# A change to a kernel

A Trainium2 kernel in raw Bass. Each change is traced through the code before it is run; then its result is given, and at the end why.

## The inputs

From the reference program:

~~~python
D_MODEL = 1024
BATCH = 1
SEQ = 256
DEPTH = 2
CONV_WIDTH = D_MODEL // 2
CONV_HEADS = 8
CONV_K = 3
POOL_WIDTH = D_MODEL // 2
POOL_WINDOWS = (2, 4, 8, 16)
POOL_GROUPS = len(POOL_WINDOWS)
POOL_GROUP_DIM = POOL_WIDTH // POOL_GROUPS
MIX_WIDTH = CONV_WIDTH + POOL_WIDTH
IN_COLS = 4 * CONV_WIDTH + 2 * POOL_WIDTH
NORM_EPS = 1e-6
N_MIXERS = 4
HEAD_DIM = 64
Q_BLOCK = 128
D_FF = 2816
EPS = 1e-6
NEG = -1e30
FORCE = 1e9
NSA_HQ = 16
NSA_HKV = 4
CMP_BLOCK = 32
CMP_STRIDE = 16
CMP_HIDDEN = 256
SEL_BLOCK = 64
SEL_TOPK = 16
NSA_WINDOW = 512
NSA_IN = NSA_HQ * HEAD_DIM + 6 * NSA_HKV * HEAD_DIM + 3 * NSA_HQ
DIFF_H = 8
DIFF_IN = 3 * DIFF_H * 2 * HEAD_DIM
GDN_H = 8
GDN_DK = 128
GDN_DV = 128
GDN_CONV = 4
GDN_CHUNK = 64
GDN_QKV = GDN_H * (2 * GDN_DK + GDN_DV)
GDN_IN = GDN_QKV + 2 * GDN_H + GDN_H * GDN_DV
SWA_HQ = 16
SWA_HKV = 4
SWA_WINDOW = 128
SWA_IN = (SWA_HQ + 2 * SWA_HKV) * HEAD_DIM
f32 = jnp.float32
_drawn_inputs = setup_inputs
def setup_inputs(seed=0):
    out = dict(first_inputs(seed))
    for name, value in second_inputs(seed + 1).items():
        if name != "x":
            out[name + "_2"] = value
    return out
def setup_inputs(seed=0):
    import zlib
    import numpy as np
    out = dict(_drawn_inputs(seed))
    spreads = {}
    factors = {'g_post': 2.785,
     'ffn1_norm_2': 5.364,
     'mix_norm_2': 3.338,
     'ffn2_norm_2': 6.351,
     'nsa_q_norm_2': 8.0,
     'nsa_k_norm_2': 8.0,
     'nsa_cmp_pos_2': 8.0,
     'diff_q_norm_2': 5.885,
     'diff_k_norm_2': 7.162,
     'diff_subln_2': 7.621}
    for name, (base, spread) in spreads.items():
        noise = np.random.default_rng([zlib.crc32(name.encode()), seed]).standard_normal(out[name].shape)
        drawn = base * np.exp(spread * noise) if base else spread * noise
        out[name] = __import__('jax').numpy.asarray(drawn.astype(out[name].dtype))
    for name, factor in factors.items():
        out[name] = (out[name] * factor).astype(out[name].dtype)
    return out
~~~

## The kernel

This version passes the check below. Parts that the changes do not touch are left out, as marked.

~~~python
import math
from contextlib import ExitStack
import concourse.bass as bass
from concourse import mybir
from concourse.alu_op_type import AluOpType as ALU
F32 = mybir.dt.float32
F32R = mybir.dt.float32r
I32 = mybir.dt.int32
ACT = mybir.ActivationFunctionType
AX = mybir.AxisListType
P = 128
T = 256
TT = T // P
D = 1024
KD = D // P
# ... lines 16 to 28 left out
NCMP = T // 16 - 1
# ... lines 30 to 52 left out
NSA_ORDER = [6, 8, 0, 10, 7, 1, 9, 4, 2, 5, 3]
N_NSA_SQ = 1 + HKV
ENTRY_FFN = {0: 0, 1: 2, 2: 3, 3: 5}
ENTRY_NSA, ENTRY_DIFF = 1, 4
OUT_BLK, OUT_NSA, OUT_DIFF = (0, 1), 3, 6
OUT_FFN = {0: 2, 1: 4, 2: 5, 3: 7}
class Tally:
    def __init__(self, sem):
        self.sem, self.n, self.it, self.per = sem, 0, None, 0
    def add(self, ins):
        ins.then_inc(self.sem, 1)
        self.n += 1
        return self.n
    def value(self, n):
        return n if self.it is None else n + self.it * self.per
def stream_items():
    items = [("w", "row", kt) for kt in range(KD)]
    cols = [("w", "in1", 0, c) for c, _ in COLS1]
# ... lines 71 to 78 stand in the diff
        if n in GATE_CHUNKS:
            items.append(side.pop(0))
    items += [("w", "out1", 1, c) for c in OUT1_ORDER]
    def ffn(q):
        got = []
        for j in range(NPAIR):
            got += [("w", "fin", q, j, 0), ("w", "fin", q, j, 1)]
            if j:
                got.append(("w", "fout", q, j - 1))
        return got + [("w", "fout", q, NPAIR - 1)]
    items += ffn(0)
    items += [("w", "nsa", c) for c in NSA_ORDER[:10]]
    items += [("w", "cmp", 0, half) for half in range(2)]
    items += [("w", "nsa", NSA_ORDER[10])]
    items += [("w", "cmp", 1, half) for half in range(2)]
    items += [("w", "nsao", c) for c in range(4)]
    items += ffn(1) + ffn(2)
    items += [("w", "diff", c) for c in DIFF_ORDER]
    items += [("w", "diffo", c) for c in range(4)]
    items += ffn(3)
    return items
def two_blocks_kernel(nc, a, out):
    ctx = ExitStack()
    with ctx:
        def sb(name, shape, dt=F32):
            return ctx.enter_context(nc.sbuf_tensor(name, shape, dt))
        def sem(name):
            return ctx.enter_context(nc.semaphore(name))
        x = sb("x", [P, TT, D])
        xn = sb("xn", [P, TT, D])
# ... lines 109 to 143 left out
        rs = sb("rs", [P, 64])
# ... lines 145 to 150 left out
        diag = xn[:, 0, :]
# ... lines 152 to 157 left out
        xT = region[:, 3072:5120].rearrange("p (k t) -> p k t", t=T)
# ... lines 159 to 168 left out
        rdiag = xn[:, 0, 0:T]
        rsB = xn[:, 1, 0:T]
# ... lines 171 to 175 left out
        cmpR = xn[:, 0, 512:992].rearrange("p (m n) -> p m n", m=CMP_TILES)
# ... lines 177 to 200 left out
        acc = ctx.enter_context(nc.psum_tensor("acc", [P, 8, 512], F32))
# ... lines 202 to 215 left out
        ada_ready = sem("ada_ready")
# ... lines 217 to 221 left out
        ss_ready = sem("ss_ready")
        rs_ready = sem("rs_ready")
        xn_ready = sem("xn_ready")
        x_half = sem("x_half")
        x_turned = sem("x_turned")
        hg_ready = sem("hg_ready")
        hT_hi_ready = sem("hT_hi_ready")
        hT_ready = sem("hT_ready")
        rsB_ps = sem("rsB_ps")
        scaled = sem("scaled")
        part_ready = sem("part_ready")
        turned = sem("turned")
        feat_hi = sem("feat_hi")
        feat_ready = sem("feat_ready")
        proj_ready = sem("proj_ready")
        win_ready = sem("win_ready")
        early_landed = sem("early_landed")
# ... lines 239 to 245 stand in the diff
        pair_sums = sem("pair_sums")
        pair_ps = sem("pair_ps")
        pair_ready = sem("pair_ready")
        rows_done = sem("rows_done")
        u_ps = sem("u_ps")
        u_ready = sem("u_ready")
        z_ready = sem("z_ready")
        y_ready = sem("y_ready")
        y_high = sem("y_high")
        gate_col_ready = sem("gate_col_ready")
        gdiag_ready = sem("gdiag_ready")
        tap_ready = sem("tap_ready")
        mixed_ps = sem("mixed_ps")
        y_ps = sem("y_ps")
        silu_ready = sem("silu_ready")
        gated = sem("gated")
        sg_turned = sem("sg_turned")
# ... lines 263 to 312 left out
        items = stream_items()
        w_raw = [r for r, it in enumerate(items) if it[0] == "w"]
        w_at = {items[r][1:]: w for w, r in enumerate(w_raw)}
# ... lines 316 to 322 left out
        def source(item):
            if item[0] == "ada":
                return a["w_ada"][item[1]][item[2] * P:(item[2] + 1) * P, 0:2 * D].rearrange("(k p) n -> p k n", p=P)
            if item[0] == "gate":
# ... lines 327 to 366 left out
        def turn_bank(v, tt, hf):
            return v[:, 4 * hf:4 * hf + 4, tt * P:(tt + 1) * P]
# ... lines 369 to 376 left out
        def _(sp):
            def load(r):
                if r >= RAW:
                    sp.wait_ge(raw_done, r - RAW + 1)
                src = source(items[r])
# ... lines 382 to 409 left out
            while r < len(items):
                if items[r][1] == "fin":
                    ffn_loads(items[r][2], r)
# ... lines 413 to 427 left out
        def _(pool):
# ... lines 429 to 439 left out
            def inverse_col(n, at):
                pool.wait_ge(ss_ready, n + 1)
                step(nc.gpsimd.tensor_scalar(ms[:, at:at + 1], stat[:, at:at + 1], EPS, None, ALU.add))
                nc.gpsimd.tensor_tensor(rs[:, at:at + 1], ms[:, at:at + 1], power[:, 0:1], ALU.pow).then_inc(rs_ready, 1)
            def inverse_halves(n, at):
# ... lines 445 to 447 left out
                nc.gpsimd.tensor_tensor(rs[:, at:at + 1], ms[:, at:at + 1], power[:, 0:1], ALU.pow).then_inc(rs_ready, 1)
# ... lines 449 to 451 left out
            def inverse_x(e):
                for tt in range(TT):
# ... lines 454 to 461 left out
                    pool.sem_inc(rs_ready, 1)
# ... lines 463 to 540 left out
            def inverse_qk(hp):
# ... lines 542 to 544 left out
                nc.gpsimd.tensor_tensor(rs[:, at], ms[:, 0:16], power[:, 0:16], ALU.pow).then_inc(qrs_ready, 1)
            def inverse_heads(n, at):
# ... lines 547 to 549 left out
                nc.gpsimd.tensor_tensor(rs[:, at], ms[:, 0:w], power[:, 0:w], ALU.pow).then_inc(qrs_ready, 1)
            def inverse_cmpk():
# ... lines 552 to 554 left out
                nc.gpsimd.tensor_tensor(rs[r, 48:49], ms[r, 32:33], power[r, 0:1], ALU.pow).then_inc(cmpk_rs, 1)
            def inverse_o(hp):
# ... lines 557 to 560 left out
                nc.gpsimd.tensor_tensor(rs[:, at], ms[:, m], power[:, 0:4], ALU.pow).then_inc(ors_ready, 1)
# ... lines 562 to 612 left out
        def q_square(h):
            if h < 3:
                return xn[:, 1, 512:1024].rearrange("p (t n) -> p t n", t=TT)
            return xn[:, :, 768:1024]
# ... lines 617 to 619 left out
        def _(act):
# ... lines 621 to 629 left out
            def split_hi(w, it=0, n=CH):
# ... lines 631 to 634 left out
                nc.scalar.activation(whi[:, w % SPL, 0:n], raw[:, r % RAW, 0:n], ACT.Copy).then_inc(hi_ready, 1)
            def split_to(w):
                while split_at[0] <= min(w, NW - 1):
                    split_hi(split_at[0], n=size(items[w_raw[split_at[0]]]))
                    split_at[0] += 1
            def sumsq_block(tt):
                act.wait_ge(x_ready, tt + 1)
                step(nc.scalar.activation(scratch[:, tt * D:(tt + 1) * D], x[:, tt, :], ACT.Square,
                                          scale=D ** -0.5, accum_out=stat[:, tt:tt + 1]))
                act.sem_inc(ss_ready, 1)
            def sumsq_tile(e, tt):
                act.wait_ge(x_ready, 2 * (e + 1) + tt + 1)
                step(nc.scalar.activation(scratch[:, tt * D:(tt + 1) * D], x[:, tt, :], ACT.Square,
                                          scale=D ** -0.5, accum_out=stat[:, tt:tt + 1]))
                act.sem_inc(ss_ready, 1)
            def entry_hi(e, tt):
                for hf in range(2):
                    act.wait_ge(hg_ready, 4 * e + 2 * tt + hf + 1)
                    nc.scalar.activation(turn_bank(hT_hi, tt, hf), turn_bank(h1, tt, hf), ACT.Copy)\
# ... lines 654 to 660 left out
            def to_features(l, tt=None, hf=None):
                b = turn_base(l, 1)
                for kt in range(KD) if hf is None else range(4 * hf, 4 * hf + 4):
                    if kt % 4 == 0:
                        act.wait_ge(turned, 4 + 2 * tt + kt // 4 + 1)
# ... lines 666 to 671 left out
                    nc.scalar.activation(dst, src, ACT.Identity, bias=shift1[:, l, kt:kt + 1],
                                         scale=gain1[:, l, kt:kt + 1]).then_inc(feat_hi, 1)
            def ffn(q):
# ... lines 675 to 678 left out
                def part_a(j, it=0):
                    act.wait_ge(chunk_used, it * 6 + (w0 + pair_at(j) + 1))
                    act.wait_ge(gated, it * 2 + (NPAIR * q + j))
                    nc.scalar.activation(silu_a[:, j % 2, :].rearrange("p (f t) -> p f t", t=T),
                                         acc[:, 0:2, T:2 * T], ACT.Copy).then_inc(part_ready, 1)
                def part_b(j, it=0):
                    act.wait_ge(chunk_used, it * 6 + (w0 + pair_at(j) + 2))
                    act.wait_ge(s_ready, it * 2 + (8 + NPAIR * q + j))
                    nc.scalar.activation(sact.rearrange("p (f t) -> p f t", t=T), acc[:, 2:4, T:2 * T], ACT.Copy)\
                      .then_inc(part_ready, 1)
                def silu_tokens():
                    act.wait_ge(chunk_used, w0 + 1)
                    act.wait_ge(rs_ready, 8 + 2 * ENTRY_FFN[q] + TT)
                    if q:
                        act.wait_ge(gated, NPAIR * q)
                    for tt in range(TT):
                        step(nc.scalar.activation(silu_a[:, 0, tt * T:(tt + 1) * T], acc[:, 0, tt * T:(tt + 1) * T],
                                                  ACT.Silu, scale=rsx[:, tt:tt + 1]))
                    act.sem_inc(scaled, 1)
                    act.sem_inc(silu_ready, 1)
                def high_tokens():
                    act.wait_ge(sg_turned, q + 1)
                    nc.scalar.activation(sT_hi[:, 0:2, :], acc[:, 6, :].rearrange("p (k t) -> p k t", t=T), ACT.Copy)\
# ... lines 702 to 727 left out
            def high_y(l, k):
                act.wait_ge(y_ready, 4 * l + (k // 2 - 1 if k >= 4 else 3 + k // 2))
                nc.scalar.activation(sT_hi[:, k:k + 2, :], y1[:, k:k + 2, :], ACT.Copy).then_inc(y_high, 1)
            def evict(n, w, dst, func=ACT.Copy):
                act.wait_ge(chunk_used, w + 1)
                nc.scalar.activation(dst, acc[:, n % 4, :], func).then_inc(proj_ready, 1)
            def evict_tokens(l, c, w):
                act.wait_ge(chunk_used, w + 1)
                b = pair_bank(l, c)
                nc.scalar.activation(p0[:, :, c * T:(c + 1) * T], acc[:, b:b + 2, 0:T], ACT.Copy).then_inc(proj_ready, 1)
            def evict_scaled(n, w, dst, width, e, banks=4):
                act.wait_ge(chunk_used, w + 1)
                if n == 0:
                    act.wait_ge(rs_ready, 8 + 2 * e + TT)
                for tt in range(TT):
                    ins = nc.scalar.activation(dst[:, tt], acc[:, n % banks, tt * T:tt * T + width], ACT.Copy,
                                               scale=rsx[:, tt:tt + 1])
                ins.then_inc(proj_ready, 1)
            act.wait_ge(c_ps, 1)
            nc.scalar.activation(cact[:, :], acc[:, 7, 0:KD], ACT.Silu).then_inc(cact_ready, 1)
            nc.scalar.activation(lam_s[:, 7:8], acc[:, 7, 0:1], ACT.Copy).then_inc(silu_ready, 1)
            def square_x(tt):
                step(nc.scalar.activation(scratch[:, tt * D:(tt + 1) * D], x[:, tt, :], ACT.Square,
                                          scale=D ** -0.5, accum_out=stat[:, tt:tt + 1]))
                act.sem_inc(ss_ready, 1)
# ... lines 753 to 760 stand in the diff
                    kt = 2 * f + k
                    step(nc.scalar.activation(h_pair[:, f % 2, k, :], xT[:, kt, :], ACT.Identity,
                                              bias=shift1[:, 0, kt:kt + 1], scale=gain1[:, 0, kt:kt + 1]))
                    nc.scalar.activation(hT_hi[:, kt, :], h_pair[:, f % 2, k, :], ACT.Copy).then_inc(feat_hi, 1)
            def evict_row_gates(at, b):
                act.wait_ge(rows_done, 2 + b)
                nc.scalar.activation(proj[:, at * 512:(at + 1) * 512], acc[:, b, :], ACT.Silu).then_inc(proj_ready, 1)
            def evict_cols(n, bank):
                c = COLS1[n][0]
                act.wait_ge(chunk_used, w_at[("in1", 0, c)] + 1)
                nc.scalar.activation(proj[:, c * 512:(c + 1) * 512], acc[:, bank, :], ACT.Copy).then_inc(proj_ready, 1)
            def pool_rows(l):
                act.wait_ge(u_ps, l + 1)
                for tt in range(TT):
                    nc.scalar.activation(pooled[:, 2 * tt:2 * tt + 2, :],
                                         acc[:, 4 + tt, :].rearrange("p (g t) -> p g t", t=T),
                                         ACT.Copy).then_inc(u_ready, 1)
            def taps(l):
                act.wait_ge(z_ready, l + 1)
                tap = A_CONV + 12 * l + 8
                for g in range(4):
                    nc.scalar.activation(v1[:, g, :], z1[:, g, :], ACT.Copy,
                                         scale=colA[:, tap + g:tap + g + 1]).then_inc(tap_ready, 1)
            def gate_diag(l):
                act.wait_ge(gate_col_ready, l + 1)
                for kt in range(KD):
                    ins = nc.scalar.activation(diag[:, kt * P:(kt + 1) * P], ident[:, :], ACT.Copy,
                                               scale=gate_col[:, kt:kt + 1])
                ins.then_inc(gdiag_ready, 1)
            def gate_row_out(l):
                act.wait_ge(gate_ps, l + 1)
                nc.scalar.activation(gate_row[:, :], acc[:, 4:6, :].rearrange("p b n -> p (b n)"), ACT.Copy)\
                  .then_inc(gate_sb, 1)
# ... lines 794 to 805 stand in the diff
            features(1)
            split_to(2)
            split_to(3)
            features(2)
            split_to(4)
            split_to(5)
            features(3)
            b0 = w_at[("in1", 0, COLS1[0][0])]
            split_to(b0)
            act.wait_ge(rows_done, 1)
            nc.scalar.activation(p0[:, :, :], acc[:, 4:6, :], ACT.Copy).then_inc(proj_ready, 2)
            split_to(b0 + 1)
            for c, b in ROW_GATES:
                evict_row_gates(c, b)
            split_to(b0 + 2)
            evict_cols(0, 7)
            pool_rows(0)
            split_to(b0 + 3)
# ... lines 824 to 831 stand in the diff
            split_to(b0 + 6)
            taps(0)
            evict_cols(4, 2)
            gate_row_out(0)
            split_to(b0 + 7)
            evict_cols(5, 3)
            for l in range(2):
                if l:
                    act.wait_ge(diag_ready, 3)
                    to_features(l, 0, 0)
                    sumsq_block(1)
                    to_features(l, 0, 1)
                    to_features(l, 1, 0)
                    to_features(l, 1, 1)
                for n, c in enumerate(IN1_ORDER):
                    if l == 0:
                        break
                    w = w_at[("in1", l, c)]
# ... lines 850 to 853 left out
                    func = ACT.Silu if c in (6, 7, 10, 11) else ACT.Copy
# ... lines 855 to 861 left out
                    if n == 7:
                        gate_diag(l)
# ... lines 864 to 870 left out
                for tt in range(TT):
# ... lines 872 to 874 left out
                    step(nc.scalar.activation(scratch[:, tt * D:(tt + 1) * D],
                                              acc[:, 4 + 2 * tt:6 + 2 * tt, :].rearrange("p b n -> p (b n)"),
                                              ACT.Square, scale=D ** -0.5, accum_out=stat[:, 2 + tt:3 + tt]))
# ... lines 878 to 885 left out
            def square_y(tt, nh):
                bank_complete(act, 1, 2 * tt + nh)
                at = 2 + tt + 2 * nh
                step(nc.scalar.activation(scratch[:, tt * D + nh * 512:tt * D + (nh + 1) * 512],
                                          acc[:, 4 + 2 * tt + nh, :], ACT.Square, scale=D ** -0.5,
# ... lines 891 to 908 left out
            def gate_rows():
                act.wait_ge(chunk_used, w_at[("nsa", 10)] + 1)
                nc.scalar.activation(gatesT, acc[0:NGATE, 1, 0:T], ACT.Copy).then_inc(gates_rows, 1)
            def evict_gates():
                act.wait_ge(gates_turned, 1)
                for tt in range(TT):
                    ins = nc.scalar.activation(pj[:, tt, NSA_IN - NGATE:NSA_IN],
                                               acc[:, 1, T + tt * NGATE:T + (tt + 1) * NGATE], ACT.Copy,
                                               scale=rsx[:, tt:tt + 1])
                ins.then_inc(proj_ready, 1)
            def square_k():
                act.wait_ge(proj_ready, 24 + 2)
                src = pj[:, :, 1536:2560].rearrange("p t (b n) -> p t b n", b=2)[:, :, :, 0:256]
                nc.scalar.activation(xn[:, :, 512:1024].rearrange("p t (b n) -> p t b n", b=2), src, ACT.Square)\
# ... lines 923 to 929 left out
            def evict_nsa_q(h):
                act.wait_ge(q_turned, h + 1)
                nc.scalar.activation(qT[:, 2 * h:2 * h + 2, :], pair_view(acc[:, 4, :]), ACT.Copy, scale=gq[:, 0:1])\
# ... lines 933 to 945 left out
            def copy_nsa(p):
# ... lines 947 to 951 left out
                if s[0] == "cmp":
                    nc.scalar.activation(pT[0:8 * NCMP, p % 2, 0:P], acc[0:8 * NCMP, b, 0:P], ACT.Copy)\
                      .then_inc(pT_act, 1)
                else:
                    n = 4 * nk(s)
                    nc.scalar.activation(pT[:, p % 2, 0:n],
                                         acc[:, b:b + 2, :].rearrange("p b n -> p (b n)")[:, 0:n], ACT.Copy)\
# ... lines 959 to 963 left out
            def copy_gelu(kv):
                act.wait_ge(g_turned, kv + 1)
                nc.scalar.activation(cmp_g[:, kv].rearrange("p c n -> p (c n)"),
                                     acc[:, 1 if kv else 4, 0:2 * HKV * NCMP], ACT.Copy).then_inc(g_sb, 1)
            def nsa_o_hi(c):
                act.wait_ge(o_turned, c + 1)
                nc.scalar.activation(sT_hi[:, 2 * c:2 * c + 2, :], pair_view(acc[:, nsa_o_bank(c), :]), ACT.Copy)\
                  .then_inc(oT_hi, 1)
            def gates_exp():
                act.wait_ge(proj_ready, 24 + 4)
                nc.scalar.activation(gates[:, :, :], pj[:, :, NSA_IN - NGATE:NSA_IN], ACT.Exp, scale=-1.0)\
# ... lines 975 to 980 left out
            def copy_kblk():
                act.wait_ge(kcn_ps, 1)
                act.wait_ge(bias_ready, 1)
                for e in range(2):
                    half = slice(e * DH, (e + 1) * DH)
                    nc.scalar.activation(kblk[half, :, e * NCMP:(e + 1) * NCMP],
                                         acc[half, 4, 384:384 + HKV * NCMP].rearrange("p (h n) -> p h n", h=HKV),
                                         ACT.Copy, scale=colB[half, B_NK:B_NK + 1]).then_inc(cmp_sb, 1)
            def copy_v60():
                act.wait_ge(cmpv_ps, 1)
                nc.scalar.activation(v60, acc[0:HKV * NCMP, 1, 256:256 + DH], ACT.Copy).then_inc(cmp_sb, 1)
# ... lines 992 to 1092 left out
            def evict_q(hp):
                act.wait_ge(qk_turned, 2 * hp + 1)
                nc.scalar.activation(qT[:, 2 * hp:2 * hp + 2, :], acc[:, 2, :].rearrange("p (h t) -> p h t", h=2),
                                     ACT.Copy, scale=gq[:, 1:2]).then_inc(qk_act, 1)
# ... lines 1097 to 1104 left out
            def copy_probs(hp, tt):
# ... lines 1106 to 1109 left out
                nc.scalar.activation(pT[:, k % 2, 0:n], acc[:, probs_bank(hp), 0:n], ACT.Copy).then_inc(pT_act, 1)
            def evict_o(hp, tt):
                k = TT * hp + tt
                act.wait_ge(pv_ps, diff_step(hp, tt))
                for h in range(2):
                    ins = nc.scalar.activation(xn[:, tt, (2 * hp + h) * P:(2 * hp + h + 1) * P],
                                               acc[:, o_bank(hp), tt * T + h * P:tt * T + (h + 1) * P], ACT.Copy,
                                               scale=psums[:, k % 4, 4 + h:5 + h])
                ins.then_inc(combined, 1)
            def square_o(hp):
                act.wait_ge(combined, diff_step(hp, 1))
                nc.scalar.activation(pd3[:, :, 0, of_pair(hp)], xn[:, :, of_pair(hp)], ACT.Square)\
                  .then_inc(osq_ready, 1)
            def turned_o_hi(hp):
                act.wait_ge(o_turned, 4 + hp + 1)
                nc.scalar.activation(sT_hi[:, 2 * hp:2 * hp + 2, :],
                                     acc[:, turned_o_bank(hp), :].rearrange("p (h t) -> p h t", h=2), ACT.Copy,
                                     scale=gsub[:, 0:1]).then_inc(oT_hi, 1)
# ... lines 1128 to 1206 left out
        def _(dve):
# ... lines 1208 to 1220 left out
            def accumulate_ada(r, kind, l, c):
                dve.wait_ge(raw_landed[r % RAW], landed_value(r))
                if kind == "ada":
# ... lines 1224 to 1231 left out
                if (kind, c) == ("gate", 3) or (kind, l, c) == ("ada", 1, KD - 1):
                    dve.sem_inc(ada_ready, 1)
            def stream_to(w):
                end = w_raw[min(w, NW - 1)] + 1
                while raw_at[0] < end:
                    r = raw_at[0]
                    if items[r][0] != "w":
                        accumulate_ada(r, *items[r])
                    else:
                        split_lo(r, size(items[r]), w_raw.index(r))
                    raw_at[0] += 1
# ... lines 1243 to 1254 left out
            def normalise(tt, n):
                dve.wait_ge(rs_ready, n)
                nc.vector.tensor_scalar(xn[:, tt, :], x[:, tt, :], rs[:, tt:tt + 1], None, ALU.mult)\
                  .then_inc(xn_ready, 1)
            def entry_scale(e, tt):
                for hf in range(2):
                    dve.wait_ge(x_turned, 4 * e + 2 * tt + hf + 1)
                    g0 = gain_at(e) + 4 * hf
                    nc.vector.tensor_tensor(turn_bank(h1, tt, hf),
                                            acc[:, 2 + 2 * tt + hf, :].rearrange("p (k t) -> p k t", t=P),
                                            colA[:, g0:g0 + 4].unsqueeze(2).to_broadcast([P, 4, P]),
                                            ALU.mult).then_inc(hg_ready, 1)
            def entry_lo(e, tt):
                for hf in range(2):
                    dve.wait_ge(hT_hi_ready, 4 * e + 2 * tt + hf + 1)
                    nc.vector.tensor_tensor(turn_bank(hT_lo, tt, hf), turn_bank(h1, tt, hf),
                                            turn_bank(hT_hi_f, tt, hf), ALU.subtract).then_inc(hT_ready, 1)
# ... lines 1272 to 1343 left out
            def ada_chunks(n):
                for _ in range(n):
                    accumulate_ada(raw_at[0], *items[raw_at[0]])
                    raw_at[0] += 1
            def row_lo(n):
                for _ in range(n):
                    r = raw_at[0]
                    split_lo(r, ROWN, w_raw.index(r))
                    raw_at[0] += 1
# ... lines 1353 to 1371 left out
                                             colB[:, 8 + 2 * f:10 + 2 * f], ALU.add))
                step(nc.vector.scalar_tensor_tensor(out=gain1[:, 0, at], in0=mod[:, 8 + 2 * f:10 + 2 * f], scalar=1.0,
                                                    in1=colA[:, A_GPRE + 2 * f:A_GPRE + 2 * f + 2], op0=ALU.add,
                                                    op1=ALU.mult))
                dve.sem_inc(pair_ready, 1)
            def features_lo(f):
                for k in range(2):
                    kt = 2 * f + k
                    dve.wait_ge(feat_hi, kt + 1)
                    nc.vector.tensor_tensor(hT_lo[:, kt, :], h_pair[:, f % 2, k, :], hT_hi_f[:, kt, :],
                                            ALU.subtract).then_inc(feat_ready, 1)
            dve.wait_ge(consts_ready, 1)
            step(nc.vector.reciprocal(pos1[:, :], pos1[:, :]))
            for g, w in enumerate(WINDOWS):
                step(nc.vector.tensor_scalar(count_fix[:, g, :], pos1[:, :], float(w), 1.0, ALU.mult, ALU.max))
            dve.sem_inc(colsd_ready, 1)
            dve.wait_ge(early_ps, 1)
            steps.add(nc.vector.tensor_copy(colA[:, 0:A_GPOST], acc[:, 7, 16:32]))
# ... lines 1390 to 1401 stand in the diff
            pair_modulation(0)
            add_pair(1, 0)
            features_lo(0)
            add_pair(1, 1)
            row_lo(1)
            pair_modulation(1)
            add_pair(2, 0)
            features_lo(1)
            row_lo(1)
            add_pair(2, 1)
            row_lo(1)
            pair_modulation(2)
            add_pair(3, 0)
            features_lo(2)
            row_lo(1)
# ... lines 1417 to 1424 stand in the diff
            nc.vector.memset(otmp[:, 0:1], 0.0).then_inc(gated, 1)
            nc.vector.memset(otmp[:, 1:2], 0.0).then_inc(scaled, 1)
            step(nc.vector.tensor_scalar(gq[:, 0:1], colB[:, B_NQ:B_NQ + 1], DH ** -0.5, None, ALU.mult))
            step(nc.vector.tensor_scalar(gq[:, 1:2], colB[:, B_DQ:B_DQ + 1], DH ** -0.5, None, ALU.mult))
            step(nc.vector.tensor_scalar(gsub[:, :], colB[:, B_SUB:B_SUB + 1], 1.0 - LAM_INIT, None, ALU.mult))
            dve.sem_inc(colsd_ready, 1)
            def modulation(l, part):
                dve.wait_ge(mod_ps, 2 * l + part)
                if part == 0:
                    step(nc.vector.tensor_tensor(mod[:, 0:16], acc[:, 3, 0:16], colB[:, 24 * l:24 * l + 16], ALU.add))
                    step(nc.vector.tensor_copy(shift1[:, l, :], mod[:, 0:8]))
                    step(nc.vector.scalar_tensor_tensor(out=gain1[:, l, :], in0=mod[:, 8:16], scalar=1.0,
                                                        in1=colA[:, A_GPRE + 8 * l:A_GPRE + 8 * l + 8], op0=ALU.add,
                                                        op1=ALU.mult))
                    dve.sem_inc(diag_ready, 1)
                else:
                    step(nc.vector.tensor_tensor(mod[:, 16:24], acc[:, 4, 16:24],
                                                 colB[:, 24 * l + 16:24 * l + 24], ALU.add))
                    nc.vector.tensor_tensor(gate_col[:, :], mod[:, 16:24],
                                            colA[:, A_GPOST + 8 * l:A_GPOST + 8 * l + 8], ALU.mult)\
                      .then_inc(gate_col_ready, 1)
                    dve.sem_inc(diag_ready, 2)
# ... lines 1447 to 1457 left out
                    if g % 2:
                        dve.sem_inc(y_ready, 1)
            def lambda_parts():
                dve.wait_ge(wsmall_landed, 48)
                lp = otmp[:, 0:2 * DH].rearrange("p (a d) -> p a d", a=2)
                lv = lam.rearrange("p (a b) d -> p a b d", b=2)
                step(nc.vector.tensor_tensor(lp, lv[:, :, 0, :], lv[:, :, 1, :], ALU.mult))
                step(nc.vector.tensor_reduce(out=lam_s[:, 0:2], in_=lp, axis=AX.X, op=ALU.add))
            def convolve(l):
                tap = A_CONV + 12 * l
                dve.wait_ge(tap_ready, 4 * (l + 1))
                for j, d in ((1, 1), (0, 2)):
                    for g in range(4):
                        step(nc.vector.scalar_tensor_tensor(
                            out=v1[:, g, d:T], in0=z1[:, g, 0:T - d], scalar=colA[:, tap + 4 * j + g:tap + 4 * j + g + 1],
                            in1=v1[:, g, d:T], op0=ALU.mult, op1=ALU.add))
            n_proj = 0
# ... lines 1475 to 1483 stand in the diff
                    ada_chunks(2)
                    dve.wait_ge(proj_ready, 10)
                    nc.vector.tensor_tensor(z1[:, :, :], pf[:, 8:12, :], pf[:, 0:4, :], ALU.mult).then_inc(z_ready, 1)
                    y_low(0, 4)
                    y_low(0, 6)
                    stream_to(b0 + 6)
                    convolve(0)
                    step(nc.vector.tensor_tensor(v1[:, :, :], v1[:, :, :], pf[:, 12:16, :], ALU.mult))
                    stream_to(b0 + 7)
                else:
                    for tt in range(TT):
                        for hf in range(2):
                            if (tt, hf) == (0, 1):
                                normalise(1, 6)
                            dve.wait_ge(feat_hi, KD + KD * tt + 4 * hf + 4)
                            step(nc.vector.tensor_copy(turn_bank(hT_hi, tt, hf), turn_bank(h1, tt, hf)))
                            nc.vector.tensor_tensor(turn_bank(hT_lo, tt, hf), turn_bank(h1, tt, hf),
                                                    turn_bank(hT_hi_f, tt, hf), ALU.subtract).then_inc(feat_ready, 1)
                for n, c in enumerate(IN1_ORDER):
# ... lines 1503 to 1511 left out
                    if n == 7:
                        modulation(l, 1)
# ... lines 1514 to 1519 left out
                for hf in range(2):
                    dve.wait_ge(proj_ready, n_proj + 11 + hf)
                    nc.vector.tensor_tensor(y1[:, 2 * hf:2 * hf + 2, :], v1[:, 2 * hf:2 * hf + 2, :],
                                            pf[:, 4 + 2 * hf:6 + 2 * hf, :], ALU.mult).then_inc(y_ready, 1)
                for hf in range(2):
                    y_low(l, 2 * hf)
# ... lines 1526 to 1528 left out
                if l == 0:
                    ada_chunks(w_raw[w_at[("in1", 1, IN1_ORDER[0])]] - raw_at[0])
                dve.wait_ge(gate_sb, l + 1)
                for tt in range(TT):
# ... lines 1533 to 1536 left out
                    step(nc.vector.tensor_tensor(
                        xn[:, tt, :], acc[:, 4 + 2 * tt:6 + 2 * tt, :].rearrange("p b n -> p (b n)"),
                        gate_row[:, :], ALU.mult))
                    if tt:
                        normalise(0, 4)
                        modulation(1, 0)
                    dve.wait_ge(rs_ready, n_rs)
                    nc.vector.scalar_tensor_tensor(out=x[:, tt, :], in0=xn[:, tt, :], scalar=rs[:, 2 + tt:3 + tt],
# ... lines 1545 to 1547 left out
            def gate_y(tt, nh):
# ... lines 1549 to 1552 left out
                return nc.vector.tensor_tensor(xn[:, tt, nh * 512:(nh + 1) * 512], acc[:, 4 + 2 * tt + nh, :],
                                               gate_row[:, nh * 512:(nh + 1) * 512], ALU.mult)
            def add_y(tt):
                dve.wait_ge(rs_ready, 7 + tt)
                for nh in range(2):
                    ns = slice(nh * 512, (nh + 1) * 512)
                    nc.vector.scalar_tensor_tensor(out=x[:, tt, ns], in0=xn[:, tt, ns], scalar=rs[:, 2 + tt:3 + tt],
# ... lines 1560 to 1575 left out
            def combine(p):
# ... lines 1577 to 1579 left out
                if s[0] == "cmp":
# ... lines 1581 to 1586 left out
                    ov = xn[:, tt, half * 512:(half + 1) * 512]
# ... lines 1588 to 1600 left out
                ov = xn[:, tt, h0 * DH:(h0 + G) * DH]
# ... lines 1602 to 1639 left out
            def reduce_k():
                dve.wait_ge(qsq_ready, 1)
                nc.vector.tensor_reduce(out=stat[:, 0:16].rearrange("p (t g) -> p t g", t=TT),
                                        in_=xn[:, :, 512:1024].rearrange("p t (g d) -> p t g d", d=DH), axis=AX.X,
                                        op=ALU.add).then_inc(sq_free, 1)
            def scale_k():
                dve.wait_ge(qrs_ready, 1)
                r = rs[:, 0:16].rearrange("p (t b h) -> p t b h", t=TT, b=2)
# ... lines 1648 to 1659 left out
            def scale_q(h):
                dve.wait_ge(qrs_ready, 2 + h)
                v = pj[:, :, q_cols(h)].rearrange("p t (g d) -> p t g d", d=DH)
                r = rs[:, 16 + 8 * h:24 + 8 * h].rearrange("p (t g) -> p t g", t=TT)
# ... lines 1664 to 1670 left out
            def build_cmp(kv, r):
# ... lines 1672 to 1682 left out
                cols = slice(2 * NCMP * r, 2 * NCMP * (r + 1))
                step(nc.vector.tensor_copy(cmp_hi[:, 1 - kv, :, cols], cmpR))
                nc.vector.tensor_tensor(cmp_lo[:, 1 - kv, :, cols], cmpR, cmp_hi_f[:, 1 - kv, :, cols], ALU.subtract)\
# ... lines 1686 to 1698 left out
            def scale_kc():
                dve.wait_ge(cmpk_rs, 1)
                for c in range(2):
                    nc.vector.tensor_scalar(kcn[:, c, :], acc[0:HKV * NCMP, 4, 256:256 + DH],
                                            rs[0:HKV * NCMP, 48:49], None, ALU.mult).then_inc(kcn_ready, 1)
# ... lines 1704 to 1807 left out
            def scale_qk(hp):
                dve.wait_ge(qrs_ready, N_NSA_SQ + hp + 1)
                for tt in range(TT):
                    v = pd3[:, tt, 0:2, of_pair(hp)].rearrange("p k (g d) -> p k g d", d=DH)
                    r = rs[:, 16 * hp + 8 * tt:16 * hp + 8 * tt + 8].rearrange("p (k g) -> p k g", k=2)
# ... lines 1813 to 1854 left out
            def scale_o(hp):
                dve.wait_ge(ors_ready, hp + 1)
                v = xn[:, :, of_pair(hp)].rearrange("p t (h d) -> p t h d", d=P)
                r = rs[:, 16 * hp:16 * hp + 4].rearrange("p (t h) -> p t h", t=TT)
# ... lines 1859 to 1911 left out
            turned_o_lo(0)
            scale_o(1)
            bias_and_max(3, 1)
            turned_o_lo(1)
            stream_to(d0 + 11 + LEAD)
            difference(3, 1)
            reduce_o(2)
            scale_o(2)
            stream_to(d0 + 14)
            reduce_o(3)
            turned_o_lo(2)
            scale_o(3)
            stream_to(d0 + 15)
            turned_o_lo(3)
            stream_to(d0 + 16)
            join(OUT_DIFF, ENTRY_FFN[3])
            ffn_all(3)
# ... lines 1929 to 1938 stand in the diff
                    if kt % 4 == 3:
                        ins.then_inc(turned, 1)
            def turn_x(e, tt):
                for kt in range(KD):
                    if kt == 0 and e:
                        pe.wait_ge(x_half, 2 * (e - 1) + tt + 1)
                    if kt == 0 and e == 0:
                        pe.wait_ge(x1_half, tt + 1)
                    if kt == 4:
                        pe.wait_ge(x_ready, 2 * (e + 1) + tt + 1)
                    ins = nc.tensor.transpose(acc[:, 2 + 2 * tt + kt // 4, (kt % 4) * P:(kt % 4 + 1) * P],
                                              x[:, tt, kt * P:(kt + 1) * P], ident[:, :])
                    if kt % 4 == 3:
                        ins.then_inc(x_turned, 1)
            def chunk_ready(w, it=0):
                pe.wait_ge(raw_done, it * 6 + (w_raw[w] + 1))
            def cols_by_tokens(w, bank, it=0, first=None, entry=None):
# ... lines 1956 to 1982 left out
            def pooled_pair(l):
                w = w_at[("in1", l, IN1_ORDER[0])]
                b0, b1 = pair_bank(l, 0), pair_bank(l, 1)
                oa, ob = (acc[:, b0:b0 + 2, 0:T], acc[:, b1:b1 + 2, 0:T])
                chunk_ready(w)
                pe.wait_ge(hi_ready, w + 2)
                for tt in range(TT):
                    for hf in range(2):
                        kts = range(4 * hf, 4 * hf + 4)
                        pe.wait_ge(feat_ready, KD + 2 * tt + hf + 1)
                        ins = tokens_part(w, oa[:, tt, :], tt, kts)
                        if (tt, hf) == (1, 1):
                            ins.then_inc(chunk_used, 1)
                        if (tt, hf) == (0, 0):
                            turn(1, 1)
                        if (tt, hf) == (0, 1) or tt:
# ... lines 1999 to 2088 left out
            def sum_pair(f):
                pe.wait_ge(pair_sums, f + 1)
                for j in range(4):
                    ins = nc.tensor.matmul(acc[:, 6, 4 * f + j:4 * f + j + 1],
                                           acc_pair[:, f % 2, j // 2, (j % 2) * P:(j % 2 + 1) * P], ones[:, 0:1],
                                           start=True, stop=True)
                ins.then_inc(pair_ps, 1)
# ... lines 2096 to 2152 left out
                ins.then_inc(u_ps, 1)
            def mix_pooled(l):
                pe.wait_ge(u_ready, TT * (l + 1))
                for g in range(4):
                    ins = nc.tensor.matmul(acc[:, 6 + g // 2, (g % 2) * T:(g % 2) * T + T], wpool[:, l, g, :],
                                           pooled[:, g, :], start=True, stop=True)
                ins.then_inc(mixed_ps, 1)
            def spread_gate(l):
                pe.wait_ge(gdiag_ready, l + 1)
                for nh in range(2):
                    ins = nc.tensor.matmul(acc[:, 4 + nh, :], ones[:, :], diag[:, nh * 512:(nh + 1) * 512],
                                           start=True, stop=True)
                ins.then_inc(gate_ps, 1)
            def sum_modulation(l, part):
                pe.wait_ge(ada_ready, 2 * l + part)
                b = 4 if part else 3
                for j in (range(0, 16) if part == 0 else range(16, 24)):
                    ins = nc.tensor.matmul(acc[:, b, j:j + 1], acc_ada[:, j * P:(j + 1) * P], ones[:, 0:1],
# ... lines 2171 to 2178 stand in the diff
                for _ in range(n):
                    nc.tensor.matmul(acc[:, 5, :], ones[:, :], xn[:, 1, 0:512], start=True, stop=True)
            turn(0, 0)
            turn(0, 1)
            clear_gates()
            sum_pair(0)
            keep_clock(1)
            row_high(0, False)
# ... lines 2187 to 2194 stand in the diff
            row_low(2)
            row_high(3, False)
            sum_pair(2)
            row_high(3, True)
            row_low(3)
            row_high(4, False)
            row_high(4, True)
            row_low(4)
            row_high(5, False)
            row_high(5, True)
            sum_pair(3)
            row_low(5)
            turn_params()
            row_high(6, False)
            row_high(6, True)
            row_low(6)
            row_last(7)
            def cols1(n):
                c, bank = COLS1[n]
                chunk_ready(w_at[("in1", 0, c)])
                cols_by_tokens(w_at[("in1", 0, c)], bank)
            pe.wait_ge(colsd_ready, 2)
            cols1(0)
            pe.wait_ge(proj_ready, 2)
            pooled_means(0)
# ... lines 2220 to 2228 stand in the diff
            cols1(5)
            n_s = n_proj = 0
            for l in range(2):
                if l:
                    turn(1, 0)
                    pooled_pair(l)
                for n, c in enumerate(IN1_ORDER):
                    w = w_at[("in1", l, c)] if l else None
                    if n < 2 or l == 0:
                        continue
                    chunk_ready(w)
                    pe.wait_ge(proj_ready, n_proj + max(n - 3, n // 2))
                    cols_by_tokens(w, n % 4)
                    if n == 3:
                        pe.wait_ge(proj_ready, n_proj + 2)
                        pooled_means(l)
                    if n == 4:
                        mix_pooled(l)
                    if n == 6:
                        sum_modulation(l, 1)
# ... lines 2249 to 2262 left out
                if l == 0:
                    sum_modulation(1, 0)
            def ffn(q, n_s):
# ... lines 2266 to 2310 left out
                pe.wait_ge(rs_ready, 8 + 2 * e + TT)
# ... lines 2312 to 2497 left out
            def nsa_turn_o(c):
# ... lines 2499 to 2505 left out
                for h in range(2):
                    for tt in range(TT):
                        ins = turn_to(nsa_o_bank(c), h * T + tt * P, xn[:, tt, (2 * c + h) * P:(2 * c + h + 1) * P])
# ... lines 2509 to 2730 left out
            def turn_o(hp):
# ... lines 2732 to 2736 left out
                for h in range(2):
                    for tt in range(TT):
                        ins = nc.tensor.transpose(acc[:, turned_o_bank(hp), h * T + tt * P:h * T + (tt + 1) * P],
                                                  xn[:, tt, (2 * hp + h) * P:(2 * hp + h + 1) * P], ident[:, :])
# ... lines 2741 to 2845 left out
~~~

## The check

Each version is built for the chip and then run in the instruction-level simulator with its race detector on. The run must end, and the outputs must be finite and agree with the reference within bounds. A version can fail by a data race, a semaphore race, a deadlock, NaN or inf, wrong values, a read of memory that it has not written, or a refusal by the build. The simulator fills memory that was never written with NaN and refuses most reads of bytes that still belong to an earlier tile.

## Change 1, to the kernel above

~~~diff
--- before.py
+++ after.py
@@ -71,8 +71,8 @@
     outs = [("w", "out1", 0, c) for c in OUT1_ORDER]
     gate = [("gate", 0, c) for c in range(4)]
     ada = [("ada", 1, kt) for kt in range(KD)]
-    items += cols[0:2] + gate[0:2] + cols[2:3] + gate[2:4] + cols[3:4] + ada[0:2] + cols[4:5] + ada[2:4] + cols[5:6]
-    items += ada[4:6] + outs[0:1] + ada[6:7] + outs[1:2] + ada[7:8] + outs[2:4]
+    items += cols[0:2] + gate[0:2] + cols[2:3] + gate[2:4] + ada[0:1] + cols[3:4] + ada[1:2] + cols[4:5] + ada[2:4]
+    items += cols[5:6] + ada[4:6] + outs[0:1] + ada[6:7] + outs[1:2] + ada[7:8] + outs[2:4]
     side = [("gate", 1, c) for c in range(4)]
     for n, c in enumerate(IN1_ORDER):
         items.append(("w", "in1", 1, c))
@@ -239,7 +239,6 @@
         early_ps = sem("early_ps")
         early_cols = sem("early_cols")
         xT_ready = sem("xT_ready")
-        xT0_ready = sem("xT0_ready")
         xn0_ready = sem("xn0_ready")
         pair_landed = [sem(f"pair_landed{i}") for i in range(PAIR_RING)]
         pair_done = sem("pair_done")
@@ -753,8 +752,7 @@
             def features(f):
                 act.wait_ge(pair_ready, f + 1)
                 if f == 0:
-                    act.wait_ge(xT_ready, 2)
-                    act.wait_ge(xT0_ready, 2)
+                    act.wait_ge(xT_ready, 2 * TT)
                 if f > 1:
                     act.wait_ge(feat_ready, 2 * (f - 1))
                 for k in range(2):
@@ -794,12 +792,14 @@
             act.wait_ge(x_landed, 16)
             square_x(0)
             square_x(1)
-            act.wait_ge(rs_ready, 1)
-            nc.scalar.activation(xn[:, 0, :], x[:, 0, :], ACT.Copy, scale=rs[:, 0:1]).then_inc(xn0_ready, 1)
-            for hf in range(2):
-                act.wait_ge(turned, 1 + hf)
-                nc.scalar.activation(turn_bank(xT, 0, hf), acc[:, hf, :].rearrange("p (k t) -> p k t", t=P), ACT.Copy)\
-                  .then_inc(xT0_ready, 1)
+            for tt in range(TT):
+                act.wait_ge(rs_ready, tt + 1)
+                nc.scalar.activation(xn[:, tt, :], x[:, tt, :], ACT.Copy, scale=rs[:, tt:tt + 1]).then_inc(xn0_ready, 1)
+            for tt in range(TT):
+                for hf in range(2):
+                    act.wait_ge(turned, 2 * tt + hf + 1)
+                    nc.scalar.activation(turn_bank(xT, tt, hf), acc[:, 2 * tt + hf, :].rearrange("p (k t) -> p k t", t=P),
+                                         ACT.Copy).then_inc(xT_ready, 1)
             split_to(0)
             features(0)
             split_to(1)
@@ -824,8 +824,8 @@
             evict_cols(1, 6)
             split_to(b0 + 4)
             evict_cols(2, 0)
+            gate_diag(0)
             split_to(b0 + 5)
-            gate_diag(0)
             high_y(0, 4)
             high_y(0, 6)
             evict_cols(3, 1)
@@ -1390,12 +1390,6 @@
             step(nc.vector.tensor_copy(colB[:, 0:B_POS], acc[:, 7, 32:32 + B_POS]))
             dve.sem_inc(early_cols, 1)
             dve.wait_ge(cact_ready, 1)
-            dve.wait_ge(rs_ready, 2)
-            nc.vector.tensor_scalar(xn[:, 1, :], x[:, 1, :], rs[:, 1:2], None, ALU.mult).then_inc(xn_ready, 1)
-            for hf in range(2):
-                dve.wait_ge(turned, 3 + hf)
-                nc.vector.tensor_copy(turn_bank(xT, 1, hf), acc[:, 2 + hf, :].rearrange("p (k t) -> p k t", t=P))\
-                  .then_inc(xT_ready, 1)
             add_pair(0, 0)
             add_pair(0, 1)
             row_lo(1)
@@ -1417,8 +1411,9 @@
             add_pair(3, 1)
             row_lo(1)
             pair_modulation(3)
+            row_lo(1)
             features_lo(3)
-            row_lo(2)
+            row_lo(1)
             dve.wait_ge(cols_ready, 1)
             steps.add(nc.vector.tensor_copy(colA[:, A_GPOST:A_N], acc[:, 7, 128 + A_GPOST:128 + A_N]))
             step(nc.vector.tensor_copy(colB[:, B_POS:B_N], acc[:, 7, 256 + B_POS:256 + B_N]))
@@ -1475,9 +1470,9 @@
             for l in range(2):
                 if l == 0:
                     b0 = w_at[("in1", 0, COLS1[0][0])]
+                    stream_to(b0 + 3)
+                    modulation(0, 1)
                     stream_to(b0 + 4)
-                    ada_chunks(2)
-                    modulation(0, 1)
                     lambda_parts()
                     pooled_y(0)
                     stream_to(b0 + 5)
@@ -1929,10 +1924,7 @@
         @block.tensor
         def _(pe):
             def turn(l, tt):
-                if l + tt:
-                    pe.wait_ge(xn_ready, 2 * l + tt)
-                else:
-                    pe.wait_ge(xn0_ready, 1)
+                pe.wait_ge(xn_ready if l else xn0_ready, tt + 1)
                 for kt in range(KD):
                     ins = nc.tensor.transpose(acc[:, turn_base(l, tt) + kt // 4, (kt % 4) * P:(kt % 4 + 1) * P],
                                               xn[:, tt, kt * P:(kt + 1) * P], ident[:, :])
@@ -2171,8 +2163,7 @@
                                            start=True, stop=True)
                 ins.then_inc(mod_ps, 1)
             def clear_gates():
-                pe.wait_ge(xT_ready, 2)
-                pe.wait_ge(xT0_ready, 2)
+                pe.wait_ge(xT_ready, 2 * TT)
                 for _, b in ROW_GATES:
                     nc.tensor.matmul(acc[:, b, :], zeros[:, 0:P], zeros[:, :], start=True, stop=False)
             def keep_clock(n):
@@ -2187,8 +2178,8 @@
             row_high(0, True)
             row_low(0)
             row_high(1, False)
+            sum_pair(1)
             row_high(1, True)
-            sum_pair(1)
             row_low(1)
             row_high(2, False)
             row_high(2, True)
@@ -2220,9 +2211,10 @@
             cols1(1)
             pe.wait_ge(proj_ready, 3)
             cols1(2)
+            pe.wait_ge(u_ready, TT)
+            sum_modulation(0, 1)
             pe.wait_ge(proj_ready, 8)
             mix_pooled(0)
-            sum_modulation(0, 1)
             cols1(3)
             cols1(4)
             spread_gate(0)
~~~

### Trace

1. Hunks in order.
 - `items`: `ada[0]` moves before `cols[3]`. The counts stay 6 cols, 4 gate, 8 ada and 4 outs.
 - `xT0_ready` is removed.
 - `features(0)` waits `xT_ready` 4.
 - ACT writes `xn[:, 0]` and `xn[:, 1]`, then copies acc banks 0 to 3 into `xT`.
 - `gate_diag(0)` moves before `split_to(b0 + 5)`.
 - DVE loses `rs_ready` 2, its `xn[:, 1]` write and its reads of banks 2 and 3.
 - One `row_lo` moves before `features_lo(3)`.
 - DVE runs `stream_to(b0 + 3)`, `modulation(0, 1)`, `stream_to(b0 + 4)`, and one `ada_chunks(2)` goes.
 - `turn` waits `xn0_ready` or `xn_ready` at tt+1.
 - `clear_gates` waits `xT_ready` 4.
 - `sum_pair(1)` moves up past `row_high(1, True)`.
 - PE waits `u_ready` 2, then runs `sum_modulation(0, 1)` before `mix_pooled(0)`.

2. Stream walk. With c for cols, g for gate and a for ada, the new order is c0 c1 g0 g1 c2 g2 g3 a0 c3 a1 c4 a2 a3 c5 a4 a5 o0 a6 o1 a7 o2 o3. `stream_to(b0 + 3)` ends at c3, having taken g0 to g3 and a0. `stream_to(b0 + 4)` takes a1 and c4, and `stream_to(b0 + 5)` takes a2, a3 and c5. The kept `ada_chunks(2)` therefore meets a4 and a5, and `stream_to(b0 + 6)` takes o0. With the old duplicate `ada_chunks(2)` kept, a `w` item would have reached `accumulate_ada`; it is gone. The total is unchanged, so later raw indices, the ffn loops included, stay put. `w_raw` and `w_at` are rebuilt from the list. The counts agree.

3. Does `turn` read unwritten or stale `xn`? ACT writes xn[:, 0] after `rs_ready` 1 and increments `xn0_ready` to 1; it writes xn[:, 1] after `rs_ready` 2 and makes it 2. `turn(0, 0)` waits 1 and `turn(0, 1)` waits 2. For l=1, `xn_ready` now starts from 0: `normalise(0, 4)` gives 1 and `normalise(1, 6)` gives 2, while `turn(1, 0)` waits 1 and `turn(1, 1)` waits 2. The old waits 2 and 3 counted the removed DVE increment. The printed lines agree; users of `xn_ready` in left-out lines cannot be read.

4. Banks 0 to 3. `turn(0, 0)` and `turn(0, 1)` raise `turned` by 2 each. ACT waits 1, 2, 3, 4 and reads banks 0, 1, 2, 3, so `xT_ready` reaches 4. `turn_base(0, tt)` is not printed, but the removed code read banks 2+hf for tile 1 at `turned` 3+hf, the same mapping. `clear_gates` writes the gate banks only after all four ACT reads complete. The Trainium skill asks that PSUM be guarded by bank; value 4 does so. Closed.

5. Does ACT block itself at start? ACT waits `rs_ready` 1 and 2, which come from Pool after `ss_ready`, raised by `square_x(0)` and `square_x(1)` earlier on ACT. PE turns need only `xn0_ready`. `features(0)` then waits 4, already posted by ACT, and `pair_ready` 1. DVE reaches that through `add_pair(0, *)`, `row_lo(1)` (hi of w0 by `split_to(0)`, before `features(0)`) and `pair_modulation(0)`, fed by `sum_pair(0)` after `clear_gates`. No cycle.

6. What did DVE's removed `rs_ready` 2 order? It stood before DVE's own read of x and rs, both now gone. Later DVE reads of rs in `normalise` have their own waits. Overwriting rs[:, 0:2] by Pool for layer 1 follows ACT's later `ss_ready`, long after the ACT copies. Later DVE writes of x come behind `gate_sb` 1, downstream of ACT's copies. `acc_pair`'s declaration is left out; whether it shares bytes with anything ACT squares into cannot be read.

7. `keep_clock(1)` reads xn[:, 1, 0:512] on PE. PE already passed `xn0_ready` 2 in `turn(0, 1)`. The next printed writer of xn[:, 1] is the DVE output multiply behind `gate_sb` 1, raised after `spread_gate` later on PE. Closed.

8. `row_lo` order. The DVE rows w0 to w5 precede `pair_modulation(3)`, the moved one is w6, and w7 follows `features_lo(3)`. Can w6 wait on features it blocks? Its hi comes from ACT `split_to(b0)`, behind `features(3)`, which waits `pair_ready` 4 (just posted) and `feat_ready` 4 (from `features_lo(1)`). Reuse of a split slot needs at most w5 used, whose feature kt 5 came from `features_lo(2)`. PE's `sum_pair(3)` before `row_low(5)` needs only `add_pair(3, *)`. No dependence on features 6 and 7. Closed.

9. `sum_pair(1)` waits `pair_sums` 2, made by `add_pair(1, 1)`. Before it DVE needs w0's lo, `pair_modulation(0)` and `features_lo(0)`; none needs row 1 on PE. It writes bank 6 columns 4 to 7, after DVE finished reading pair 0 in `pair_modulation(0)`, which precedes `add_pair(1, *)`. Row banks are distinct from 6. Closed.

10. `sum_modulation(0, 1)` writes bank 4 columns 16 to 23. Earlier readers are the p0 eviction (`proj_ready` 2 waited) and `pool_rows`, which reads bank 4+tt. Does a read remain in flight? `u_ready` rises once per tt and PE waits TT=2, so both reads are complete. Data: `ada_ready` 1 comes at g3. The item a0 may accumulate concurrently, but `ada` loads carry `0:2 * D`, 2048 columns matching j 0 to 15, while this sum reads j 16 to 23. The next bank 4 writer, `spread_gate`, waits `gdiag_ready`, behind `gate_col_ready`, behind DVE's read. Bank 4 is guarded at both ends.

11. The new chain. ACT runs `split_to(b0+2)`, evict 0, `pool_rows`, `split_to(b0+3)`, evict 1, `split_to(b0+4)`, evict 2, `gate_diag`. DVE takes lo b0+3, needing the ACT hi before evict 1, then waits `mod_ps` 1. PE posts that after `cols1(2)` and `u_ready` 2; `cols1(2)` needs hi and lo b0+2 and `proj_ready` 3, all earlier. Then `gate_col_ready` frees ACT. `split_to(b0+4)` can need at most earlier chunks, of which b0 to b0+2 are used before PE's `sum_modulation`. Lo b0+4 needs hi b0+4, ahead of `gate_diag`. Even a two-slot ring does not close a cycle.

12. `proj_ready` 8 is 2 + 4 row gates + evict 0 + evict 1, all before `gate_diag`. So `mix_pooled` on banks 6 and 7 runs, `pooled_y(0)` follows, and `high_y(0, 4)` gets `y_ready` 1. `gate_diag` overwrites xn[:, 0], last read by `turn(0, 0)`, whose results ACT itself consumed. Closed.

13. Weighing: no fault is found. The riskiest new access is the early bank 4 write, closed by `pe.wait_ge(u_ready, TT)`. What remains is left-out aliasing around the removed DVE wait and unseen users of `xn_ready`. The forecast is a pass.

Verdict before the run: it passes the check (chance of passing: 87 in 100).

### Result

The version passed the check. It also gave the right result on a Trainium2 chip.

## Why change 1 passed

A near version failed with a data race:

~~~text
PsumBankConflict: PSUM bank conflict (core 0): PE WRITE(acc) and the earlier Activation READ(acc) both use PSUM bank 4, partitions 0-31, and nothing orders them: the earlier instruction is Activation instruction #47 and engine PE is only synchronized with Activation instructions through #45.
Prior Instruction I-1188 : ACT Activation wait:S[u_ps]>=1 out=[dt.float32@region_set+5120:[[7168, 128], [1, 512]]] in=[dt.float32@acc_set+2048:[[4096, 128], [1, 512]], 0, 1, 0] func=ActivationFunctionType.Copy  update:S[u_ready]++1
[cut]
~~~

From that version to this one:

~~~diff
--- before.py
+++ after.py
@@ -2212,4 +2212,5 @@
             pe.wait_ge(proj_ready, 3)
             cols1(2)
+            pe.wait_ge(u_ready, TT)
             sum_modulation(0, 1)
             pe.wait_ge(proj_ready, 8)
~~~

The place nearest to breaking is PSUM bank 4. `sum_modulation(0, 1)` writes `acc[:, 4, 16:24]`, while `pool_rows(0)` reads `acc[:, 4 + tt, :]`, which is bank 4 at tt 0.

Before the change the write stood after `pe.wait_ge(proj_ready, 8)`. The count 8 is 2 from p0, 4 row gates, `evict_cols(0, 7)` and `evict_cols(1, 6)`. ACT issues that last eviction after `pool_rows(0)`, so the wait covered the read. `mix_pooled(0)`, which then stood between that wait and the write, also waits for `u_ready` 2 itself.

The change moves the write ahead of both waits. `proj_ready` 3 is met by the first row gate. `cols1(2)` also needs the high part of chunk b0 + 2, but ACT makes that before `evict_cols(0, 7)` and `pool_rows(0)`. The added `pe.wait_ge(u_ready, TT)` closes the gap: each `pool_rows` copy increments `u_ready`, and both must complete.

The near version differs only by that wait. Its message names a PE write and an ACT read of bank 4, Activation #47, with `S[u_ps]>=1` and `S[u_ready]++1`, and PE synchronized only through #45. That read is a `pool_rows` copy. The PE instruction is not named; it is likely the first matmul of `sum_modulation(0, 1)`.

The Trainium skill's PSUM page states the rule, guard by bank and quadrant rather than address; the message enforces it. This version also gave the right result on the chip.

The trace in hindsight. The forecast was right, and step 10 decided it: two `u_ready` increments, one per tt, precede the bank 4 write. Step 2 has one false aside: "a `w` item would have reached `accumulate_ada`". With `ada_chunks(2)` kept after `stream_to(b0 + 4)`, it would take a2 and a3, both `ada` items; `stream_to(b0 + 5)` would take c5, and the later call a4 and a5. The verdict did not use this. Steps 8 and 11 rest on the waits inside `split_hi`, and step 9 on the row banks, which are not printed; step 8's bound of w5 holds for any size of the split ring. The pass leaves no failure from the doubts about `acc_pair` and about other users of `xn_ready`.

When a PE write to a PSUM bank is moved ahead of a semaphore wait, find which reader of that bank the old wait covered through ACT's issue order, and check that a remaining or added wait still covers that reader's completion.
